# A change to a kernel

A Trainium2 kernel in Tile. Each change is traced through the code before it is run; then its result is given, and at the end why.

## The inputs

From the reference program:

~~~python
D_MODEL = 2048
BATCH = 1
SEQ = 512
DEPTH = 1
GRID_W = 64
CTX_LEN = 256
SSM_WIDTH = D_MODEL // 2
SSM_GROUP = 16
SSM_GROUPS = SSM_WIDTH // SSM_GROUP
SSM_STATE = 64
FFT_WIDTH = D_MODEL - SSM_WIDTH
FFT_GROUPS = 4
FFT_GROUP = FFT_WIDTH // FFT_GROUPS
N_BRANCH = 2
IN_WIDTH = SSM_WIDTH + FFT_WIDTH + N_BRANCH * D_MODEL
D_FF = 4 * D_MODEL
ALPHA = (2 * DEPTH) ** 0.25
BETA = (8 * DEPTH) ** -0.25
LN_EPS = 1e-5
DT_MIN = 1e-3
DT_MAX = 1e-1
POS_BASE = 10000.0
kernel_name = "hybrid_s5_fnet_dit_trunk"
_first_inputs = setup_inputs
_narrow_inputs = setup_inputs
~~~

The reference program's inputs, by name, type and shape:

~~~text
x: float32 [1, 512, 2048]
c: float32 [1, 2048]
ctx: float32 [1, 256, 2048]
c_ctx: float32 [2048]
w_mod: float32 [1, 2048, 12288]
b_mod: float32 [1, 12288]
w_in: float32 [1, 2048, 6144]
lam_re: float32 [1, 2, 64, 64]
lam_im: float32 [1, 2, 64, 64]
log_step: float32 [1, 2, 64]
ssm_b_re: float32 [1, 2, 64, 64, 16]
ssm_b_im: float32 [1, 2, 64, 64, 16]
ssm_c_re: float32 [1, 2, 64, 16, 64]
ssm_c_im: float32 [1, 2, 64, 16, 64]
d_skip: float32 [1, 1024]
w_glu: float32 [1, 1024, 1024]
w_ps: float32 [1, 1024, 2048]
w_pf: float32 [1, 1024, 2048]
w_o: float32 [1, 2048, 2048]
ln1_g: float32 [1, 2048]
ln1_b: float32 [1, 2048]
w_up: float32 [1, 2048, 8192]
w_down: float32 [1, 8192, 2048]
ln2_g: float32 [1, 2048]
ln2_b: float32 [1, 2048]
~~~

## The kernel

This version passes the check below. Parts that the changes do not touch are left out, as marked.

~~~python
import math
import numpy as np
import concourse.bass as bass
import concourse.tile as tile
from concourse import mybir
F32 = mybir.dt.float32
F32R = mybir.dt.float32r
I32 = mybir.dt.int32
AF = mybir.ActivationFunctionType
OP = mybir.AluOpType
D = 2048
T = 512
TC = 256
KT = D // 128
ALPHA = 2.0 ** 0.25
EPS = 1e-5
SL = 8
NJ, NJC = T // SL, TC // SL
NP = NJ + NJC
NDIR = (4, 2, 2, 2, 2, 2, 2, 2)
NF = 5 * NJ
def _consts():
# ... lines 23 to 50 left out
def layout(x, c, ctx, c_ctx, w_mod, b_mod, w_in, lam_re, lam_im, log_step, ssm_b_re, ssm_b_im,
           ssm_c_re, ssm_c_im, d_skip, w_glu, w_ps, w_pf, w_o, ln1_g, ln1_b, w_up, w_down, ln2_g, ln2_b):
    A = lambda v: np.asarray(v)
    C = np.ascontiguousarray
# ... lines 55 to 69 left out
    def narrow(w):
        n = w.shape[1] // 128
        return C(w.reshape(8, 128, n, 128).transpose(2, 1, 0, 3).reshape(n // 2, 2, 128, 1024)
                 .transpose(0, 2, 1, 3)).reshape(n // 2, 128, 2048)
# ... lines 74 to 84 left out
    def par(v):
        s = v.reshape(2, 16, 4, 64).transpose(3, 1, 0, 2).reshape(64, 128)
        p = v.reshape(2, 16, 2, 2, 64).transpose(3, 4, 1, 0, 2).reshape(128, 64)
        return C(np.concatenate([np.concatenate([s, s], 0), p], 1))
    o["lamr"], o["lami"] = par(lr), par(li)
    o["lstp"] = par(np.repeat(ls[:, :, None], 64, 2))
    def bc(a, b):
        v = np.concatenate([a, b], 0)
        return C(v.reshape(128, 2, 16, 4, 16).transpose(2, 0, 1, 3, 4)).reshape(16, 128, 128)
# ... lines 94 to 101 left out
class Stream:
    def __init__(self, nc, raw, hi, lo, nraw, ahead):
        self.nc, self.raw, self.hi, self.lo = nc, raw, hi, lo
        self.nraw, self.ahead = nraw, ahead
        self.units, self.jobs = [], []
        self.loaded, self.njob, self.nload = {}, 0, 0
        self.ready, self.low = [], [nc.vector]
        self.pins = set()
    def add(self, ap, cuts=None):
        u = len(self.units)
        self.units.append(ap)
        if cuts is None:
            w = ap.shape[1] // 2
            cuts = ((0, w), (w, w))
        for c, w in cuts:
            self.jobs.append((u, c, w))
    def plain(self, ap, f, hold=False):
        self.jobs.append((len(self.units), f, hold))
        self.units.append(ap)
    def load(self):
        u = self.nload
        self.nload += 1
        if u in self.loaded:
            return
        ap = self.units[u]
        t = self.raw.tile([128, 2048], F32, name="raw", tag="raw")
        w = ap.shape[-1] * (ap.shape[1] if len(ap.shape) == 3 else 1)
        d = t[:, :w]
        self.nc.sync.dma_start(d if len(ap.shape) == 2 else d.rearrange("p (a b) -> p a b", a=ap.shape[1]), ap)
        self.loaded[u] = t
    def fill(self, n=None):
        cur = self.jobs[self.njob][0] if self.njob < len(self.jobs) else len(self.units)
        while self.nload < min([len(self.units)] + [u + (n or self.nraw) for u in {cur} | self.pins]):
            self.load()
    def step(self):
# ... lines 137 to 141 left out
        else:
            r = self.loaded[u][:, c:c + w]
            h = self.hi.tile([128, 1024], F32R, name="whi", tag="whi")
            l = self.lo.tile([128, 1024], F32R, name="wlo", tag="wlo")
# ... lines 146 to 150 left out
    def pump(self):
        self.fill()
        if self.jobs[self.njob][0] in self.loaded and self.njob < len(self.jobs) and callable(self.jobs[self.njob][1]):
            self.step()
    def prepare(self):
        while self.njob < len(self.jobs) and len(self.ready) < 1 + self.ahead:
            c, hold = self.jobs[self.njob][1:]
            if callable(c) and hold:
                break
            self.step()
    def take(self):
        self.prepare()
        return self.ready.pop(0)
class Slots:
    def __init__(self):
        self.now, self.pe, self.post, self.gens = 0, {}, {}, []
    def later(self, k, f, pe=False):
        (self.pe if pe else self.post).setdefault(self.now + k, []).append(f)
    def gen(self, g, rate):
        f = [g, rate, 0.0]
        self.gens.append(f)
        return f
# ... lines 173 to 191 left out
    def flush(self, *gens):
        while any(g in self.gens for g in gens) or (not gens and (self.pe or self.post or self.gens)):
            self.run()
        if gens:
            self.settle()
    def settle(self):
        while self.pe or self.post:
            self.run()
def trunk(tc, I, out, dbg=None):
    nc = tc.nc
    V, S, G, P, Q = nc.vector, nc.scalar, nc.gpsimd, nc.tensor, nc.sync
    pools = []
    def pool(name, bufs=1, side="left", **k):
        p = tc.tile_pool(name=name, bufs=bufs, side=side, **k)
        h = p.__enter__()
        pools.append(p)
        return h, p
    def close(p):
        pools.remove(p)
        p.__exit__(None, None, None)
    ms = tc.manual_schedule()
    ms.__enter__()
    def show(name, ap):
        if dbg is not None and name in dbg:
            Q.dma_start(dbg[name], ap)
# ... lines 217 to 222 left out
    def mmps(name="mm"):
        return psum.tile([128, 512], F32, name=name, tag="mm", bufs=6)
    def axps(name="ax"):
        return psum.tile([128, 512], F32, name=name, tag="ax", bufs=2)
    def small(pl, w, name, bufs=2, dt=F32):
        return pl.tile([128, w], dt, name=name, tag=name, bufs=bufs)
    def const_in(name, shape):
        t = const.tile(shape, F32, name="c_" + name)
        Q.dma_start(t, I[name])
        return t
# ... lines 233 to 250 left out
    def bstats(z):
        st = const.tile([128, 4, 6], F32, name="bst", tag="bst", bufs=2)
        for k in range(4):
            V.bn_stats(st[:, k], z[:, k * 512:(k + 1) * 512])
        return st
    def moments(*stats):
        n = len(stats)
        mv = const.tile([128, 2, 2], F32, name="bmv", tag="bmv", bufs=2)
        for i, s_ in enumerate(stats):
            V.bn_aggr(mv[:, i], s_.rearrange("p a b -> p (a b)"))
        r = rsqrt(mv[:, :n, 1], n)
        nb = small(const, 2, "bnb")[:, :n]
        V.scalar_tensor_tensor(nb, mv[:, :n, 0], 0.125, r, op0=OP.mult, op1=OP.mult)
        V.tensor_scalar(r, r, -0.125, None, op0=OP.mult)
        m = [(r[:, i:i + 1], nb[:, i:i + 1]) for i in range(n)]
        return m if n > 1 else m[0]
    def mm3(ps, a, b, start, stop):
        (ah, al), (bh, bl) = a, b
        P.matmul(ps, ah, bh, start=start, stop=False)
        P.matmul(ps, ah, bl, start=False, stop=False)
        P.matmul(ps, al, bh, start=False, stop=stop)
    def transposes(src, alloc=axps):
        ps = alloc()
        for k in range(4):
            P.transpose(ps[:, k * 128:(k + 1) * 128], src[:, k * 128:(k + 1) * 128], ident)
        return ps
# ... lines 277 to 288 left out
    uT = uf.tile([128, 8, T], F32, name="uT")
    f1 = uf.tile([128, 2, 2, 256], F32, name="f1")
    st, st_p = pool("start")
    xn2 = st.tile([128, 8, T], F32, name="xn2")
    xnT = lambda k: uT[:, k] if k < 8 else xn2[:, k - 8]
    X = big.tile([128, 8, D], F32, name="X", tag="HM")
# ... lines 295 to 307 left out
    one01 = const.tile([128, 3], F32, name="one01")
# ... lines 309 to 311 left out
    modT = const.tile([128, 96], F32, name="modT")
    modC = const.tile([128, 32], F32, name="modC")
    mt = {}
    def mload(i):
        if i < 32:
            mt[i] = st.tile([128, 2048], F32, name="mraw", tag="mraw", bufs=3)
            Q.dma_start(mt[i], I["wmodh"][i // 4, i % 4])
    W = Stream(nc, rawp, hip, lop, 3, 2)
# ... lines 320 to 323 left out
    cc = const.tile([128, KT, 2], F32, name="cc")
    for i, src in enumerate((cT, ccT)):
        S.activation(cc[:, :, i], src, AF.Sigmoid)
        V.tensor_tensor(cc[:, :, i], cc[:, :, i], src, OP.mult)
# ... lines 328 to 330 left out
    def mstep(acc, w, col, first):
        if first:
            V.tensor_scalar(acc, w, col, None, op0=OP.mult)
        else:
            V.scalar_tensor_tensor(acc, w, col, acc, op0=OP.mult, op1=OP.add)
    class Mod:
        def __init__(self, q):
            self.q, self.ps, self.nd, self.accs = q, None, NDIR[q], []
        def add(self, lhs, rhs, last):
            first = self.ps is None
            if first:
                self.ps = axps("cols")
            P.matmul(self.ps[:2], lhs, rhs, start=first, stop=last)
        def unit(self, r):
# ... lines 345 to 348 left out
            for k in range(4):
# ... lines 350 to 354 left out
                if kt == 0:
                    self.accs = [st.tile([128, 512], F32, name=n, tag=n, bufs=2) for n in ("macl", "macc")]
# ... lines 357 to 359 left out
        def finish(self):
            for i, a in enumerate(self.accs):
                self.add(one01[:, i:i + 2], a, i == 1)
            self.row = st.tile([2, 512], F32, name="mrow", tag="mrow", bufs=1)
            S.activation(self.row, self.ps[:2], AF.Copy)
        def cols(self):
            ps = axps("mcol")
            for j in range(4):
                P.transpose(ps[:, 2 * j:2 * j + 2], self.row[:, j * 128:(j + 1) * 128], ident[:2, :2])
            pv = ps[:, :8].rearrange("p (s k v) -> p s k v", s=2, v=2)
            for i, dst in enumerate((modT, modC)):
                for s_ in range(2):
                    o = 16 * s_ + 2 * self.q
                    V.tensor_tensor(dst[:, o:o + 2], pv[:, s_, :, i], bmodT[:, o:o + 2], OP.add)
    def features(q):
        hs = []
        for k in (2 * q, 2 * q + 1):
            h = st.tile([128, T], F32, name="hr", tag="hr", bufs=2)
            S.activation(h, xnT(k), AF.Identity, scale=modT[:, 16 + k:17 + k], bias=modT[:, k:k + 1])
            S.activation(HM[:, 0, k], h, AF.Copy)
            hs.append(h)
        for k, h in zip((2 * q, 2 * q + 1), hs):
            V.tensor_tensor(HM[:, 1, k], h, HM[:, 0, k], OP.subtract)
    def part(q, i):
        wh, wl = W.take()
        for t in range(3):
            for kk in range(2):
                k = 2 * q + kk
                c = (2 * t + kk) * 128
                mm3(keep[3 * i + t], (wh[:, c:c + 128], wl[:, c:c + 128]), (HM[:, 0, k], HM[:, 1, k]), k == 0, k == KT - 1)
    md = Mod(0)
    pos = {}
    def xpos(tt):
        for c in range(2):
            pos[tt, c] = ps = mmps()
            P.matmul(ps, psel[:64, tt * 128:(tt + 1) * 128], ptab[:64, c * 512:(c + 1) * 512], start=True, stop=True)
# ... lines 396 to 409 left out
    def xturn(tt, both):
        for k4 in range(4):
            ps = transposes(xts[tt][:, k4 * 512:(k4 + 1) * 512], mmps)
            dst = (uT if k4 < 2 else xn2)[:, 4 * (k4 % 2):4 * (k4 % 2) + 4, tt * 128:(tt + 1) * 128]
            if both and k4 % 2:
                V.tensor_copy(dst, ps.rearrange("p (a b) -> p a b", a=4))
            else:
                S.activation(dst, ps.rearrange("p (a b) -> p a b", a=4), AF.Copy)
# ... lines 418 to 433 left out
    HM = big.tile([128, 2, KT, T], F32R, name="h", tag="HM")
# ... lines 435 to 462 left out
    sl = Slots()
    later = sl.later
    macc = {}
    def mod_units():
        for c in range(2, 6):
            for s_ in range(4):
                for r in range(4):
                    yield I["wmod"][c - 2, s_, r], lambda raw, u, c=c, s_=s_, r=r: mod_unit(raw, c, s_, r)
    def mod_unit(raw, c, s_, r):
        if r == 0:
            macc[0] = const.tile([128, 512], F32, name="macc", tag="macc", bufs=2)
# ... lines 474 to 478 left out
        def row():
            ps = axps()
            P.transpose(ps[:16, :128], modT[:, 16 * c:16 * c + 16], ident)
            def post():
                t = const.tile([16, 128], F32, name="mrow")
                S.activation(t, ps[:16, :128], AF.Copy)
                Q.dma_start(dM[c // 4], t)
            later(0, post)
        def pe():
            ps = axps()
            for j in range(4):
                P.matmul(ps[:, j:j + 1], acc[:, j * 128:(j + 1) * 128], ones, start=True, stop=True)
            later(0, lambda: V.tensor_tensor(modT[:, o:o + 4], ps[:, :4], bmodT[:, o:o + 4], OP.add))
            if c in (2, 5) and s_ == 3:
                later(2, row, pe=True)
        if r == 3:
            later(3, pe, pe=True)
    mu = mod_units()
    def queue(units, nmod=0):
        done = 0
        for i, (ap, cuts) in enumerate(units):
            W.add(ap, cuts)
            while done < (i + 1) * nmod // len(units):
                W.plain(*next(mu))
                done += 1
    whole = lambda n, us: [(I[n][u], None) for u in us]
    def product(nh, rhs, kts, n=T):
        ps = mmps()
        per = kts // nh
        for h in range(nh):
            wh, wl = W.take()
            def body():
                for k in range(per):
                    kt = h * per + k
                    mm3(ps[:, :n], (wh[:, k * 128:(k + 1) * 128], wl[:, k * 128:(k + 1) * 128]), rhs(kt),
                        kt == 0, kt == kts - 1)
            sl.run(body)
        return ps
    hrhs = lambda k: (HM[:, 0, k], HM[:, 1, k])
    ff, ff_p = pool("fft", side="left")
    CTt = ff.tile([128, 4, NF], F32, name="ctt")
    STt = ff.tile([128, 4, NF], F32, name="stt")
    Q.dma_start(CTt, I["ct"].rearrange("p (a b) -> p a b", a=4))
    Q.dma_start(STt, I["st"].rearrange("p (a b) -> p a b", a=4))
    NQ = ff.tile([128, 4, 128], F32, name="NQ")
    G.memset(NQ, 0.0)
    MIR = slice(255, 63, -1)
    NM = T - NF
    queue(whole("wi", range(2)), 2)
    for m in range(2):
        ps = product(2, hrhs, KT)
        later(0, lambda ps=ps, m=m: S.activation(uT[:, 6 + m], ps, AF.Copy))
    sl.settle()
    def context(tt):
        def f(raw, u):
            W.pins.add(u)
            r, nb = moments(bstats(raw))
            S.activation(raw, raw, AF.Identity, scale=r, bias=nb)
            def pe(k4):
                ps = transposes(raw[:, k4 * 512:(k4 + 1) * 512])
                if k4 == 3:
                    W.pins.remove(u)
                later(0, lambda: S.activation(xcT[:, 4 * k4:4 * k4 + 4, tt * 128:(tt + 1) * 128],
                                              ps.rearrange("p (a b) -> p a b", a=4), AF.Copy))
            for k4 in range(4):
                later(2 + k4 // 2, lambda k4=k4: pe(k4), pe=True)
        return f
    def cfeatures():
        for k in range(KT):
            t = cw.tile([128, TC], F32, name="hcr", tag="hcr", bufs=2)
            V.tensor_scalar(t, xcT[:, k], modC[:, 16 + k:17 + k], modC[:, k:k + 1], op0=OP.mult, op1=OP.add)
            S.activation(hc[:, 0, k], t, AF.Copy)
            V.tensor_tensor(hc[:, 1, k], t, hc[:, 0, k], OP.subtract)
            if k % 2:
                yield
# ... lines 554 to 565 left out
    def step1(g):
        XY = ff.tile([128, 4, 2, 128], F32, name="XY", tag="XY", bufs=2)
# ... lines 568 to 580 left out
    def step2(g, XY):
# ... lines 582 to 585 left out
        def evac():
            At = ff.tile([128, NF], F32, name="At", tag="At", bufs=1)
            S.activation(At, pa[:, :NF], AF.Copy)
            for i, (op, po) in enumerate(((OP.subtract, OP.add), (OP.add, OP.subtract))):
                r = ff.tile([128, T], F32, name="fr", tag="fr", bufs=2)
                V.tensor_tensor(r[:, NM:], At, pb[:, :NF], op)
                V.tensor_tensor(r[:, :NM], At[:, MIR], pb[:, MIR], po)
                Q.dma_start(pfs[2 * g + i], r)
        evac()
    box = {}
    def piece(g):
        nxt = step1(g + 1) if g < 3 else None
        step2(g, box.pop(g))
        box[g + 1] = nxt
    def last():
        pn = mmps()
        for tt in range(4):
            P.matmul(pn[:, :NF], NQ[:, tt], CTt[:, tt], start=tt == 0, stop=tt == 3)
        nqr = ff.tile([128, T], F32, name="nqr", tag="fr", bufs=2)
        S.activation(nqr[:, NM:], pn[:, :NF], AF.Copy)
        S.activation(nqr[:, :NM], pn[:, MIR], AF.Copy)
        for g in range(4):
            Q.dma_start(pfs[2 * g + 1, 32 * g:32 * g + 1], nqr[32 * g:32 * g + 1])
# ... lines 609 to 618 left out
    xcT = cx.tile([128, KT, TC], F32, name="xcT")
    hc = cx.tile([128, 2, KT, TC], F32R, name="hc")
    prmp, prm_p = pool("prm", side="right")
    prm = {n: prmp.tile([128, w], F32, name="f_" + n) for n, w in
# ... lines 623 to 625 left out
    def fexp(x, n):
        w = x.shape[1]
        mk = lambda nm, dt=F32: pp_.tile([128, w], dt, name=nm, tag=nm, bufs=1)
        k, r, p, i = mk("e_k"), mk("e_r"), mk("e_p"), mk("e_i", I32)
        o = pp_.tile([128, w], F32, name=n, tag=n, bufs=1)
        V.tensor_scalar(o, x, -110.0, 95.0, op0=OP.max, op1=OP.min)
        V.tensor_scalar(k, o, 1.0 / math.log(2.0), 12582912.0, op0=OP.mult, op1=OP.add)
        V.tensor_scalar(k, k, -12582912.0, None, op0=OP.add)
# ... lines 634 to 648 left out
    def cmul(eng, ore, oim, ar, ai, br, bi, t):
        eng.tensor_tensor(ore, ar, br, OP.mult)
        eng.tensor_tensor(t, ai, bi, OP.mult)
        eng.tensor_tensor(ore, ore, t, OP.subtract)
        eng.tensor_tensor(oim, ar, bi, OP.mult)
        eng.tensor_tensor(t, ai, br, OP.mult)
        eng.tensor_tensor(oim, oim, t, OP.add)
    def params():
        mk = lambda nm, w=192, tag=None: pp_.tile([128, w], F32, name=nm, tag=tag or nm, bufs=1)
# ... lines 658 to 660 left out
        pwt = pp_.tile([128, 16, 2, 72], F32, name="pwt")
# ... lines 662 to 673 left out
        for cc in (-6.28125, -1.93500518798828125e-3, -3.019915981956753e-7):
            V.scalar_tensor_tensor(an, k, cc, an, op0=OP.mult, op1=OP.add)
        V.tensor_scalar(an, an, 3.1415925, -3.1415925, op0=OP.min, op1=OP.max)
        S.activation(si, an, AF.Sin)
        S.activation(k, an, AF.Abs)
# ... lines 679 to 707 left out
        tp = pp_.tile([128, 16, 8, 4], F32, name="pw_t")
# ... lines 709 to 736 left out
    for m in range(8):
        ps = product(2, hrhs, KT)
        def evac(ps=ps, m=m):
            u = cw.tile([128, T], F32, name="usl", tag="usl", bufs=2)
            S.activation(u, ps, AF.Copy)
            S.dma_start(dUl[m], u)
        later(0, evac)
        if m == 4:
            fcf = sl.gen(cfeatures(), 1.5)
    sl.flush(fcf)
    W.low = [G]
    for m in range(8):
        ps = product(2, lambda k: (hc[:, 0, k], hc[:, 1, k]), KT, TC)
        def evac(ps=ps, m=m):
            u = cw.tile([128, T], F32, name="usl", tag="usl", bufs=2)
            S.activation(u[:, :TC], ps[:, :TC], AF.Copy)
            S.dma_start(dUc[m], u[:, :TC])
        later(0, evac)
    W.low = [V]
    sl.flush(fpar)
# ... lines 757 to 760 left out
    dsk = ss.tile([16, 64], F32, name="dsk")
    i16 = ss.tile([16, 16], F32, name="i16")
    Q.dma_start(dsk, I["dsk"])
    Q.dma_start(i16, I["i16"])
    def stages(gb, base):
        b, hh = divmod(gb, 2)
        g0 = 4 * gb
        o = {}
        at_ = lambda k, f, pe=False: later(max(base + k + 1, 0), f, pe)
        def load():
            o["bcs"] = ss.tile([128, 4, 2, 4, 16], F32, name="bcs", tag="bcs", bufs=1)
            Q.dma_start(o["bcs"].rearrange("p a b c d -> p (a b c d)"), I["bc"][gb])
            pk = ss.tile([128, 2, 72], F32, name="pkb", tag="pkb", bufs=3)
            Q.dma_start(pk, dPw[:, gb])
            for i, n in enumerate(("pr", "pi")):
                o[n] = pk[:, i].rearrange("p (d g n) -> p d g n", d=2, n=9)
            for n, t in prm.items():
                w = t.shape[1] // 16
                o[n] = t[:, w * gb:w * (gb + 1)].rearrange("p (d x) -> p d x", d=2)
        def loadu():
            U = o["U"] = ss.tile([128, 4, NP], F32, name="Ut", tag="Ut", bufs=3)
            for dst, src, n in ((U[:, :, :NJ], dUl, NJ), (U[:, :, NJ:], dUc, NJC)):
                Q.dma_start(dst, bass.AP(tensor=src.tensor, offset=src.offset + (b * 128 + 64 * hh) * SL * n,
                                         ap=[[n, 128], [16 * SL * n, 4], [1, n]]))
        def fbt():
            B1, B2, C1, C2 = (o["bcs"][:, i] for i in range(4))
            bt = o["bt"] = ss.tile([128, 2, 2, 4, 16], F32, name="bt", tag="bt", bufs=3)
            x1 = o["x1"] = ss.tile([128, 2, 2, 4, 16], F32, name="x1", tag="x1", bufs=2)
            t = ss.tile([128, 2, 4, 16], F32, name="btt", tag="btt", bufs=1)
            par = lambda n: o[n][:, :, :, None].to_broadcast([128, 2, 4, 16])
            V.tensor_tensor(bt[:, 0], par("cr"), B1, OP.mult)
            V.tensor_tensor(t, par("cis"), B2, OP.mult)
            V.tensor_tensor(bt[:, 0], bt[:, 0], t, OP.add)
            V.tensor_tensor(bt[:, 1], par("ncr"), B2, OP.mult)
            V.tensor_tensor(t, par("nci"), B1, OP.mult)
            V.tensor_tensor(bt[:, 1], bt[:, 1], t, OP.add)
            S.activation(x1[:, 0], C1, AF.Copy, scale=sgn)
            S.activation(x1[:, 1], C2, AF.Copy)
        def wop(e, dst, n, i, d):
            a = o[n][:, d]
            a = a[:, :, 0:SL] if d == 0 else a[:, :, 1:SL + 1]
            e.tensor_tensor(dst.rearrange("p g (c s) -> p g c s", s=SL),
                            a[:, :, None, :].to_broadcast([128, 4, 16, SL]),
                            o["bt"][:, i, d][:, :, :, None].to_broadcast([128, 4, 16, SL]), OP.mult)
        def vop(e, dst, n, i, d):
            e.tensor_tensor(dst.rearrange("p g (n c) -> p g n c", c=16),
                            o[n][:, d][:, :, :, None].to_broadcast([128, 4, 9, 16]),
                            o["x1"][:, i, d][:, :, None, :].to_broadcast([128, 4, 9, 16]), OP.mult)
        def wpool():
            o["wa"] = [ss.tile([128, 4, 128], F32, name="wa", tag="wa", bufs=3) for _ in range(2)]
            for d in range(2):
                wop(G, o["wa"][d], "pr", 0, d)
        def wdve(d):
            t = ss.tile([128, 4, 144], F32, name="tb", tag="tb", bufs=1)
            wop(V, t[:, :, :128], "pi", 1, d)
            V.tensor_tensor(o["wa"][d], o["wa"][d], t[:, :, :128], OP.add)
        def wtr(d):
            ps = axps()
            for g in range(4):
                P.transpose(ps[:, g * 128:(g + 1) * 128], o["wa"][d][:, g], ident)
            if d == 0:
                o["Wt"] = ss.tile([128, 2, 4, 128], F32, name="Wt", tag="Wt", bufs=1)
            later(0, lambda: S.activation(o["Wt"][:, d], ps.rearrange("p (a b) -> p a b", a=4), AF.Copy))
        def vpool():
            o["Vt"] = ss.tile([128, 2, 4, 144], F32, name="Vt", tag="Vt", bufs=3)
            for d in range(2):
                vop(G, o["Vt"][:, d], "pr", 0, d)
        def vdve(d):
            t = ss.tile([128, 4, 144], F32, name="tbv", tag="tb", bufs=1)
            vop(V, t, "pi", 1, d)
            V.tensor_tensor(o["Vt"][:, d], o["Vt"][:, d], t, OP.subtract)
        def pmat(h):
            if h == 0:
                o["Ps"] = ss.tile([16, 4, 240], F32, name="Ps", tag="Ps", bufs=1)
                o["ds"] = ss.tile([16, 4, 16], F32, name="ds", tag="ds", bufs=1)
            Ps, ds = o["Ps"], o["ds"]
            ps = axps()
            for i in range(2):
                g = 2 * h + i
                P.matmul(ps[:16, i * 256:i * 256 + 128], o["bt"][:, 0, 0, g], o["Vt"][:, 0, g, 0:128], start=True, stop=True)
                P.matmul(ps[:16, i * 256 + 128:i * 256 + 256], o["bt"][:, 0, 1, g], o["Vt"][:, 1, g, 16:144], start=True, stop=True)
            pv = ps[:16].rearrange("p (g d n) -> p g d n", g=2, d=2)
            def post():
                gs = slice(2 * h, 2 * h + 2)
                S.activation(Ps[:, gs, 112:240], pv[:, :, 0], AF.Copy)
                S.activation(Ps[:, gs, 0:112], pv[:, :, 1, 0:112], AF.Copy)
                V.tensor_tensor(ds[:, gs], i16[:, None, :].to_broadcast([16, 2, 16]),
                                dsk[:, g0 + 2 * h:g0 + 2 * h + 2, None].to_broadcast([16, 2, 16]), OP.mult)
                V.tensor_tensor(ds[:, gs], ds[:, gs], pv[:, :, 1, 112:128], OP.add)
                V.tensor_tensor(Ps[:, gs, 112:128], Ps[:, gs, 112:128], ds[:, gs], OP.add)
            later(0, post)
        def pstore():
            S.dma_start(dP[gb], o["Ps"].rearrange("p a b -> p (a b)"))
        def tload():
            o["Tt"] = ss.tile([128, 4, 128], F32, name="Tt", tag="Tt", bufs=1)
            for g in range(4):
                Q.dma_start(o["Tt"][:, g], bass.AP(tensor=dP.tensor, offset=dP.offset + gb * 16 * 960 + g * 240,
                                                   ap=[[960, 16], [16, SL], [1, 128]]))
        def etab(part):
            dg = lambda t: t.rearrange("p (d g) n -> p d g n", d=2)
            if part == 0:
                o["Er"] = ss.tile([128, 4, NP], F32, name="Er", tag="Er", bufs=2)
                o["Ei"] = ss.tile([128, 4, NP], F32, name="Ei", tag="Ei", bufs=2)
                G.memset(o["Er"][:, :, 0:1], 1.0)
                G.memset(o["Ei"][:, :, 0:1], 0.0)
                G.tensor_copy(dg(o["Er"])[:, :, :, 1], o["c8"])
                G.tensor_copy(dg(o["Ei"])[:, :, :, 1], o["s8"])
            Er, Ei = o["Er"], o["Ei"]
            Et = ss.tile([128, 4, 32], F32, name="Et", tag="Et", bufs=1)
            for n in ((2, 4, 8, 16), (32,), (64,))[part]:
                h = n // 2
                cmul(G, Er[:, :, n:n + 1], Ei[:, :, n:n + 1], Er[:, :, h:h + 1], Ei[:, :, h:h + 1],
                     Er[:, :, h:h + 1], Ei[:, :, h:h + 1], Et[:, :, 0:1])
                w = min(n, NP - n) - 1
                br, bi = (e[:, :, n:n + 1].to_broadcast([128, 4, w]) for e in (Er, Ei))
                cmul(G, Er[:, :, n + 1:n + 1 + w], Ei[:, :, n + 1:n + 1 + w], Er[:, :, 1:1 + w], Ei[:, :, 1:1 + w],
                     br, bi, Et[:, :, :w])
        def drive(d):
            ps = axps()
            for g in range(4):
                P.matmul(ps[:, g * NP:(g + 1) * NP], o["Wt"][:, d, g], o["U"][:, g], start=True, stop=True)
            pv = ps[:, :4 * NP].rearrange("p (a b n) -> p a b n", a=2, b=2)
            if d == 0:
                o["re"] = ss.tile([128, 2, 2, NP], F32, name="re", tag="re", bufs=2)
                o["im"] = ss.tile([128, 2, 2, NP], F32, name="im", tag="im", bufs=2)
            def post():
                for i, n in ((0, "re"), (1, "im")):
                    for par in range(2):
                        src = pv[64 * i:64 * i + 64, :, par]
                        dst = o[n][64 * par:64 * par + 64, d]
                        if d == 0:
                            S.activation(dst[:, :, NJC:], src[:, :, :NJ], AF.Copy)
                            S.activation(dst[:, :, :NJC], src[:, :, NJ:], AF.Copy)
                        else:
                            S.activation(dst, src[:, :, ::-1], AF.Copy)
            later(0, post)
        fl = lambda t: t.rearrange("p d g n -> p (d g) n")
        def rot(i):
            re, im = fl(o["re"]), fl(o["im"])
            n = ("vr", "vi")[i]
            v = o[n] = ss.tile([128, 4, NP], F32, name=n, tag=n, bufs=1)
            t = ss.tile([128, 4, NP], F32, name="vt", tag="vt", bufs=1)
            x, y, op = ((re, im, OP.add), (im, re, OP.subtract))[i]
            V.tensor_tensor(v, x, o["Er"], OP.mult)
            V.tensor_tensor(t, y, o["Ei"], OP.mult)
            V.tensor_tensor(v, v, t, op)
        def scan():
            for n, v in (("re", "vr"), ("im", "vi")):
                h = fl(o[n])
                for k in range(4):
                    V.tensor_tensor_scan(h[:, k], o["r8"][:, k // 2, k % 2:k % 2 + 1].to_broadcast([128, NP]),
                                         o[v][:, k], 0.0, OP.mult, OP.add)
        def back(i):
            s_ = slice(NJC - 1, NP - 1)
            hr, hi = fl(o["re"]), fl(o["im"])
            if i == 0:
                o["Hs"] = ss.tile([128, 2, 4, NJ], F32, name="Hs", tag="Hs", bufs=1)
            pa, pb, op = ((hr, hi, OP.subtract), (hi, hr, OP.add))[i]
            v = ss.tile([128, 4, NP], F32, name="bv", tag=("vr", "vi")[i], bufs=1)
            t = ss.tile([128, 4, NP], F32, name="bt_", tag="vt", bufs=1)
            V.tensor_tensor(v[:, :, :NJ], pa[:, :, s_], o["Er"][:, :, s_], OP.mult)
            V.tensor_tensor(t[:, :, :NJ], pb[:, :, s_], o["Ei"][:, :, s_], OP.mult)
            for par in range(2):
                p_ = slice(64 * par, 64 * par + 64)
                for d in range(2):
                    o_ = o["Hs"][64 * i:64 * i + 64, d].rearrange("p (a b) n -> p a b n", b=2)[:, :, par]
                    if d == 1:
                        o_ = o_[:, :, ::-1]
                    V.tensor_tensor(o_, v[p_, 2 * d:2 * d + 2, :NJ], t[p_, 2 * d:2 * d + 2, :NJ], op)
        def readout():
            ps = axps()
            for g in range(4):
                y = ps[:, g * NJ:(g + 1) * NJ]
                P.matmul(y, o["Tt"][:, g], o["U"][:, g, :NJ], start=True, stop=False)
                P.matmul(y, o["Vt"][:, 0, g, 16:144], o["Hs"][:, 0, g], start=False, stop=False)
                P.matmul(y, o["Vt"][:, 1, g, 0:128], o["Hs"][:, 1, g], start=False, stop=True)
            def post():
                Y = ss.tile([128, 4 * NJ], F32, name="Y", tag="Y", bufs=1)
                S.activation(Y, ps[:, :4 * NJ], AF.Copy)
                S.dma_start(bass.AP(tensor=dY.tensor, offset=dY.offset + gb * 4 * 8192, ap=[[NJ, 128], [8192, 4], [1, NJ]]),
                            Y.rearrange("p (g j) -> p g j", g=4))
            later(0, post)
        def yload():
            o["yT"] = ss.tile([128, SL, NJ], F32, name="yT", tag="yT", bufs=1)
            for g in range(8):
                Q.dma_start(o["yT"][16 * g:16 * g + 16],
                            bass.AP(tensor=dY.tensor, offset=dY.offset + (8 * b + g) * 8192,
                                    ap=[[NJ, 16], [16 * NJ, SL], [1, NJ]]))
        def gelu(i):
            y = o["yT"][:, ::-1]
            if i == 0:
                o["yv"] = ss.tile([128, SL, NJ], F32, name="yv", tag="yv", bufs=1)
            v = o["yv"]
            if i == 0:
                S.activation(v, y, AF.Square)
                S.activation(v, v, AF.Copy, scale=0.044715, bias=1.0)
            elif i == 1:
                V.tensor_tensor(v, v, y, OP.mult)
            elif i == 2:
                S.activation(v, v, AF.Tanh, scale=math.sqrt(2.0 / math.pi))
            elif i == 3:
                V.scalar_tensor_tensor(v, v, 1.0, y, op0=OP.add, op1=OP.mult)
            elif i == 4:
                S.activation(v, v, AF.Copy, scale=0.5)
                S.dma_start(dG[b], v.rearrange("p a b -> p (a b)"))
        for k, f, *a in ((-3, load), (0, fbt), (1, wpool), (2, vpool), (2, wdve, 0), (3, wdve, 1),
                         (3, etab, 0), (4, etab, 1), (5, etab, 2), (4, vdve, 0), (5, vdve, 1), (4, loadu),
                         (8, rot, 0), (9, rot, 1), (9, scan), (9, pstore), (10, tload), (10, back, 0), (11, back, 1)):
            at_(k, lambda f=f, a=a: f(*a))
        for k, f, *a in ((4, wtr, 0), (5, wtr, 1), (6, drive, 0), (7, drive, 1), (7, pmat, 0), (8, pmat, 1),
                         (13, readout)):
            at_(k, lambda f=f, a=a: f(*a), pe=True)
        if hh == 1:
            at_(14, yload)
            for i, k in enumerate((16, 17, 17, 18, 18)):
                at_(k, lambda i=i: gelu(i))
    for gb in range(16):
        stages(gb, 4 * gb)
    for m in range(32):
        ps = product(2, hrhs, KT)
        def evac(ps=ps, m=m):
            t = sp.tile([128, 512], F32, name="sg", tag="sp", bufs=2)
            S.activation(t, ps, AF.Sigmoid)
            S.dma_start(sgs[m], t)
        later(0, evac)
    def fparts(i):
        def f(raw, u):
            for k in range(4 * i, 4 * i + 4):
                r = raw[:, (k % 4) * 512:(k % 4 + 1) * 512]
                S.activation(HM[:, 0, k], r, AF.Copy)
                V.tensor_tensor(HM[:, 1, k], r, HM[:, 0, k], OP.subtract)
        return f
    for i in range(2):
        W.plain(pfs[4 * i:4 * i + 4].rearrange("k p t -> p k t"), fparts(i), hold=True)
    queue(whole("wpf", range(1, 7)) + [(I["wpf"][7][:, :1024], ((0, 1024),))])
    queue(whole("wglu", range(4)), 4)
    queue([(I["wpf"][7][:, 1024:], ((0, 1024),))])
    queue(whole("wps", range(8)), 8)
    queue(whole("wo", range(16)), 4)
    queue(whole("wo", range(16)))
    for _ in range(2):
        W.pump()
    def gparts(b):
        t = sp.tile([128, 512], F32, name="gtl", tag="sp", bufs=2)
        Q.dma_start(t, dG[b])
        def split():
            S.activation(HM[:, 0, 8 + b], t, AF.Copy)
            V.tensor_tensor(HM[:, 1, 8 + b], t, HM[:, 0, 8 + b], OP.subtract)
        return split
    for b in range(6):
        later(2 * b, lambda b=b: later(2, gparts(b)))
    def pf(m, pl):
        sf = pl.tile([128, 512], F32, name="sfl", tag="pfl", bufs=2)
        Q.dma_start(sf, sgs[m])
        ps = product(1, hrhs, 8)
        def evac():
            V.tensor_tensor(sf, sf, ps, OP.mult)
            later(0, lambda: S.dma_start(mfs[m], sf))
        later(0, evac)
    for m in range(15):
        pf(m, sp)
    sl.settle()
    for f in [gparts(b) for b in (6, 7)]:
        f()
    close(sp_p)
    close(prm_p)
    close(ss_p)
    W.ahead = 3
    gl, gl_p = pool("glu", side="left")
    ys = gl.tile([128, 2, 8, T], F32R, name="ys")
    sp, sp_p = pool("merge", side="right")
    for m in range(8):
        gt = sp.tile([128, 512], F32, name="gt", tag="gt", bufs=2)
        Q.dma_start(gt, dG[m])
        ps = product(1, lambda k: hrhs(8 + k), 8)
        def evac(ps=ps, m=m, gt=gt):
            t = sp.tile([128, 512], F32, name="gs", tag="sgt", bufs=3)
            S.activation(t, ps, AF.Sigmoid)
            V.tensor_tensor(t, t, gt, OP.mult)
            S.activation(ys[:, 0, m], t, AF.Copy)
            V.tensor_tensor(ys[:, 1, m], t, ys[:, 0, m], OP.subtract)
        evac()
    pf(15, sp)
    show("ys", raw32(ys[:, 0]))
    for m in range(16):
        sgt = sp.tile([128, 512], F32, name="sgt", tag="sgt", bufs=3)
        mft = sp.tile([128, 512], F32, name="mft", tag="mft", bufs=3)
        Q.dma_start(sgt, sgs[16 + m])
        Q.dma_start(mft, mfs[m])
        ps = product(1, lambda k: (ys[:, 0, k], ys[:, 1, k]), 8)
        def evac(ps=ps, m=m, sgt=sgt, mft=mft):
            V.tensor_tensor(sgt, sgt, ps, OP.mult)
            V.tensor_tensor(sgt, sgt, mft, OP.add)
            S.activation(HM[:, 0, m], sgt, AF.Copy)
            V.tensor_tensor(HM[:, 1, m], sgt, HM[:, 0, m], OP.subtract)
        if m < 15:
            later(0, evac)
        else:
            evac()
    sl.settle()
    close(sp_p)
    close(gl_p)
    show("mg", raw32(HM[:, 0]))
    zp, zp_p = pool("z", side="left")
    Z = zp.tile([128, 4, D], F32, name="Z")
    stt = zp.tile([128, 4, 4, 6], F32, name="stt")
    lnp, lnp_p = pool("ln", side="right")
    wo, wo_p = pool("wo", side="right")
    m2 = wo.tile([128, D], F32, name="m2")
    Q.dma_start(m2, dM[0:1].rearrange("o a b -> o (a b)").to_broadcast([128, D]))
    def wo_block(cb, tts):
        cs = slice(cb * 512, (cb + 1) * 512)
        pss = {tt: mmps() for tt in tts}
        xp = {}
        def fetch(tt):
            x = xp[tt] = wo.tile([128, 512], F32, name="xr", tag="xr", bufs=4)
            Q.dma_start(x, I["x"][tt * 128:(tt + 1) * 128, cs])
            t = wo.tile([128, 512], F32, name="pos", tag="pos", bufs=2)
            Q.dma_start(t, I["posr"][:, cs] if cb < 2 else
                        I["posc"][tt * 128:(tt + 1) * 128, cb * 512 - 1024:cb * 512 - 512])
            G.tensor_tensor(x, x, t, OP.add)
        for hf in range(8):
            wh, wl = W.take()
            if hf % 2 == 1 and hf // 2 < len(tts):
                fetch(tts[hf // 2])
            def body():
                for tt in tts:
                    ts = slice(tt * 128, (tt + 1) * 128)
                    for k in range(2):
                        kt = 2 * hf + k
                        mm3(pss[tt], (HM[:, 0, kt, ts], HM[:, 1, kt, ts]),
                            (wh[:, k * 512:(k + 1) * 512], wl[:, k * 512:(k + 1) * 512]), kt == 0, kt == KT - 1)
            sl.run(body)
        def evac(tt):
            V.tensor_tensor(Z[:, tt, cs], pss[tt], m2[:, cs], OP.mult)
            V.scalar_tensor_tensor(Z[:, tt, cs], xp[tt], ALPHA, Z[:, tt, cs], op0=OP.mult, op1=OP.add)
            V.bn_stats(stt[:, tt, cb], Z[:, tt, cs])
        for i, tt in enumerate(tts):
            later(i // 2, lambda tt=tt: evac(tt))
    def norms(tts):
        quad = lambda c: slice(c * 512, (c + 1) * 512)
        ms_ = moments(*[stt[:, tt] for tt in tts])
        st2 = [const.tile([128, 4, 6], F32, name="bst", tag="bst", bufs=2) for _ in tts]
        yield
        for tt, (r, nb) in zip(tts, ms_):
            for h in range(2):
                z = Z[:, tt, h * 1024:(h + 1) * 1024]
                S.activation(z, z, AF.Identity, scale=r, bias=nb)
            yield
        gb = {}
        def fetch(c):
            for n in ("g1", "b1"):
                gb[n, c] = lnp.tile([128, 512], F32, name="gb", tag="gb", bufs=4)
                Q.dma_start(gb[n, c], I[n][:, quad(c)].to_broadcast([128, 512]))
        fetch(0)
        for c in range(6):
            if c < 3:
                fetch(c + 1)
            for i, tt in enumerate(tts):
                if c < 4:
                    V.tensor_tensor(Z[:, tt, quad(c)], Z[:, tt, quad(c)], gb["g1", c], OP.mult)
                    G.tensor_tensor(Z[:, tt, quad(c)], Z[:, tt, quad(c)], gb["b1", c], OP.add)
                if c > 1:
                    V.bn_stats(st2[i][:, c - 2], Z[:, tt, quad(c - 2)])
                yield
        ms_ = moments(*st2)
        yield
        for tt, (r, nb) in zip(tts, ms_):
            ts = slice(tt * 128, (tt + 1) * 128)
            for k4 in range(4):
                n2 = const.tile([128, 512], F32, name="n2", tag="macc", bufs=2)
                S.activation(n2, Z[:, tt, quad(k4)], AF.Identity, scale=r, bias=nb)
                def pe(k4=k4, n2=n2, ts=ts):
                    ps = transposes(n2)
                    def post():
                        hr = lnp.tile([128, 4, 128], F32, name="hr2", tag="hr2", bufs=2)
                        for k in range(4):
                            kt = 4 * k4 + k
                            S.activation(hr[:, k], ps[:, k * 128:(k + 1) * 128], AF.Identity,
                                         scale=modT[:, 64 + kt:65 + kt], bias=modT[:, 48 + kt:49 + kt])
                        d = [HM[:, i, 4 * k4:4 * k4 + 4, ts] for i in range(2)]
                        S.activation(d[0], hr, AF.Copy)
                        V.tensor_tensor(d[1], hr, d[0], OP.subtract)
                    later(0, post)
                later(2, pe, pe=True)
                yield
            Q.dma_start(dX[tt], Z[:, tt])
    for b in range(8):
        queue(whole("wup", range(8 * b, 8 * b + 8)), 2 if 0 < b < 5 else 0)
        if b < 7:
            queue(whole("wdn", range(8 * b, 8 * b + 8)), 2 if 0 < b < 5 else 0)
            if b == 0:
                queue(whole("wup", range(8)))
                queue(whole("wdn", range(8)))
        else:
            queue(whole("wdn", range(56, 64)))
            queue([(I["wdn"][56 + u], None if u % 2 == 0 else ((0, 1024),)) for u in range(8)])
            ulast = len(W.units)
            queue([(I["wdn"][56 + u][:, 1024:], ((0, 1024),)) for u in range(1, 8, 2)])
    for cb in range(4):
        wo_block(cb, (0, 1))
    sl.settle()
    W.low = [V, G]
    fa = sl.gen(norms((0, 1)), 0.8)
    for cb in range(4):
        wo_block(cb, (2, 3))
    sl.flush(fa)
    close(wo_p)
    ml, ml_p = pool("mlp", side="left")
    at = {}
    def up(m, t0, t1):
        n = t1 - t0
        ps = product(2, lambda k: (HM[:, 0, k, t0:t1], HM[:, 1, k, t0:t1]), KT, n)
        def evac():
            if t0 == 0:
                at[m] = (ml.tile([128, T], F32R, name="ah", tag="ah", bufs=8),
                         ml.tile([128, T], F32R, name="al", tag="al", bufs=8))
            ah, al = at[m]
            r = ml.tile([128, T], F32, name="rl", tag="rl", bufs=2)
            S.activation(r[:, :n], ps[:, :n], AF.Relu)
            V.tensor_tensor(r[:, :n], r[:, :n], r[:, :n], OP.mult)
            S.activation(ah[:, t0:t1], r[:, :n], AF.Copy)
            V.tensor_tensor(al[:, t0:t1], r[:, :n], ah[:, t0:t1], OP.subtract)
        return evac
    def down(tts, hfs, pss):
        for hf in hfs:
            wh, wl = W.take()
            def body():
                for tt in tts:
                    ts = slice(tt * 128, (tt + 1) * 128)
                    for k in range(2):
                        kt = 2 * hf + k
                        mm3(pss[tt], (at[kt][0][:, ts], at[kt][1][:, ts]),
                            (wh[:, k * 512:(k + 1) * 512], wl[:, k * 512:(k + 1) * 512]),
                            hf == hfs[0] and k == 0, hf == hfs[-1] and k == 1)
            sl.run(body)
    def plus(ps, tt, cb, first):
        z = Z[:, tt, cb * 512:(cb + 1) * 512]
        if first:
            S.activation(z, ps, AF.Copy)
        else:
            V.tensor_tensor(z, z, ps, OP.add)
    fb = sl.gen(norms((2, 3)), 1)
    for tts in ((0, 1), (2, 3)):
        for m in range(8):
            ev = up(m, 128 * tts[0], 128 * tts[0] + 256)
            later(0, ev) if m < 7 else ev()
        for cb in range(4):
            pss = {tt: mmps() for tt in tts}
            down(tts, range(4), pss)
            for i, tt in enumerate(tts):
                later(i, lambda ps=pss[tt], tt=tt, cb=cb: plus(ps, tt, cb, True))
        if tts[0] == 0:
            sl.flush(fb)
            close(lnp_p)
            W.low = [V]
    m5p, m5p_p = pool("m5", side="right")
    m5 = m5p.tile([128, D], F32, name="m5")
    def residual():
        for cb in range(4):
            cs = slice(cb * 512, (cb + 1) * 512)
            for tt in range(4):
                x1 = m5p.tile([128, 512], F32, name="x1", tag="x1", bufs=1)
                Q.dma_start(x1, dX[tt, :, cs])
                yield
                V.tensor_tensor(Z[:, tt, cs], Z[:, tt, cs], m5[:, cs], OP.mult)
                V.scalar_tensor_tensor(Z[:, tt, cs], x1, ALPHA, Z[:, tt, cs], op0=OP.mult, op1=OP.add)
        yield
    fr = None
    for blk in range(1, 7):
        for m in range(8):
            ev = up(m, 0, T)
            later(0, ev) if m < 7 else ev()
        if blk == 6:
            Q.dma_start(m5, dM[1:2].rearrange("o a b -> o (a b)").to_broadcast([128, D]))
# ... lines 1236 to 1240 left out
    for m in range(8):
        ev = up(m, 0, T)
        later(0, ev) if m < 7 else ev()
        if m == 0:
            fr = sl.gen(residual(), 1.5)
    sl.flush(fr)
    F = big.tile([128, 8, D], F32, name="F", tag="HM")
# ... lines 1248 to 1254 left out
    def accum(ps, tt, cb, stats):
        cs = slice(cb * 512, (cb + 1) * 512)
        t = ml.tile([128, 512], F32, name="dt", tag="rl", bufs=2)
        V.tensor_tensor(t, ps, m5[:, cs], OP.mult)
        V.tensor_tensor(Z[:, tt, cs], Z[:, tt, cs], t, OP.add)
        if stats:
            V.bn_stats(stt[:, tt, cb], Z[:, tt, cs])
    def final(tt, w, engines):
        r, nb = moments(stt[:, tt])
        yield
        for c, e in zip(range(0, D, w), engines):
            z = Z[:, tt, c:c + w]
            S.activation(z, z, AF.Identity, scale=r, bias=nb)
            if w == 1024:
                yield
            e.tensor_tensor(z, z, F[:, 0, c:c + w], OP.mult)
            e.tensor_tensor(z, z, F[:, 1, c:c + w], OP.add)
            yield
            Q.dma_start(out[tt * 128:(tt + 1) * 128, c:c + w], z)
    for cb in range(4):
        pss = {tt: mmps() for tt in (0, 1)}
        down((0, 1), range(4), pss)
        for tt in (0, 1):
            later(tt, lambda ps=pss[tt], tt=tt, cb=cb: accum(ps, tt, cb, True))
    def finals():
        yield
        for tt in (0, 1):
            yield from final(tt, 1024, (V, G))
    W.low = [G, V]
    ff_ = sl.gen(finals(), 1)
    for cb in range(4):
        pss = {tt: mmps() for tt in (2, 3)}
        down((2, 3), range(3), pss)
        for tt in (2, 3):
            later(tt - 2, lambda ps=pss[tt], tt=tt, cb=cb: accum(ps, tt, cb, False))
    ws = [W.take() for _ in range(4)]
    sl.flush(ff_)
# ... lines 1292 to 1318 left out
def kernel(**inputs):
# ... lines 1320 to 1323 left out
    aps = {n[3:]: nc.dram_tensor(n, a.shape, mybir.dt.from_np(a.dtype), kind="ExternalInput").ap()
           for n, a in arrays.items()}
    out = nc.dram_tensor("out", (T, D), F32, kind="ExternalOutput").ap()
# ... lines 1327 to 1332 left out
~~~

## The check

Each version is built for the chip and then run in the instruction-level simulator with its race detector on. The run must end, and the outputs must be finite and agree with the reference within bounds. A version can fail by a data race, a semaphore race, a deadlock, NaN or inf, wrong values, a read of memory that it has not written, or a refusal by the build. The simulator fills memory that was never written with NaN and refuses most reads of bytes that still belong to an earlier tile. Tile gives a tile its slot at its first write; tiles of one tag take their slots in the order in which the code first writes them, while other ready work may be reordered; a deadlock over slots is found when the kernel is built.

## Change 1, to the kernel above

~~~diff
--- before.py
+++ after.py
@@ -972,7 +972,7 @@
             at_(k, lambda f=f, a=a: f(*a), pe=True)
         if hh == 1:
             at_(14, yload)
-            for i, k in enumerate((16, 17, 17, 18, 18)):
+            for i, k in enumerate((15, 16, 16, 17, 17)):
                 at_(k, lambda i=i: gelu(i))
     for gb in range(16):
         stages(gb, 4 * gb)
@@ -1007,8 +1007,8 @@
             S.activation(HM[:, 0, 8 + b], t, AF.Copy)
             V.tensor_tensor(HM[:, 1, 8 + b], t, HM[:, 0, 8 + b], OP.subtract)
         return split
-    for b in range(6):
-        later(2 * b, lambda b=b: later(2, gparts(b)))
+    for b in range(8):
+        later(min(2 * b, 13), lambda b=b: later(2, gparts(b)))
     def pf(m, pl):
         sf = pl.tile([128, 512], F32, name="sfl", tag="pfl", bufs=2)
         Q.dma_start(sf, sgs[m])
@@ -1020,8 +1020,6 @@
     for m in range(15):
         pf(m, sp)
     sl.settle()
-    for f in [gparts(b) for b in (6, 7)]:
-        f()
     close(sp_p)
     close(prm_p)
     close(ss_p)
~~~

### Trace

1. The diff, hunk by hunk.
 - Hunk 1: the five `gelu` steps of each odd `gb` move from k = 16, 17, 17, 18, 18 to 15, 16, 16, 17, 17. They touch `yT` and `yv` (one buffer each) and DRAM `dG[b]`.
 - Hunk 2: `gparts(b)` is scheduled for all eight b at offset `min(2 * b, 13)`, with its split two slots later. It touches tag "sp" (two buffers), `dG[b]` and `HM[:, :, 8 + b]`.
 - Hunk 3: the two direct `gparts` calls for b = 6, 7 after `sl.settle()` are removed. What went with them is their place after every pending slot.

2. The slot clock. `later` files work at `self.now + k`. All sixteen `stages(gb, 4 * gb)` calls come before the 32 sigmoid products with no `sl.run` between, so they share one base N0. Each of the 32 products calls `sl.run(body)` twice (`product(2, hrhs, KT)`), giving 64 slots. `queue`, `W.plain` and `W.pump` call no `run`. The body of `run` is left out; one slot per call is taken from the printed use of `now` as a slot counter. The `gparts` loop then starts at N0+64. The fifteen `pf` products use one slot each, N0+64 to N0+78.

3. Does the earlier gelu still follow its data? For b = 0, `gb` = 1, base 4: `readout` is at 4+13+1 = 18, `yload` at 19, `gelu(0)` at 20, `gelu(1)` and `gelu(2)` at 21, `gelu(3)` and `gelu(4)` at 22. For the last, base 60: readout 74, yload 75, gelu 76, 77, 77, 78, 78. Each step's code follows its predecessor's, and same-slot pairs are filed in index order. `yT` and `yv` are next written 8 slots later, after the final `S.dma_start(dG[b], ...)`. This closes on program order plus Tile's tracked dependencies.

4. Who writes `dG[b]` before `Q.dma_start(t, dG[b])`? The write for b sits at base 4(2b+1) plus 18, which is 8b+22. The read sits at 64 + min(2b, 13), because the lambda calls `gparts(b)` in that slot and only the split waits two more.
 - b = 0: write 22, read 64.
 - b = 3: write 46, read 70.
 - b = 5: write 62, read 74.
 - b = 6: write 70, read 76.
 - b = 7: write 78, read 64+13 = 77.
 For b = 7 the read is emitted one slot before the write.

5. Could b = 7 be rescued by an offset? Both schedules are filed outside `run`, relative to `now`, and the difference between their bases is the 64 calls of step 2, so a common convention of incrementing before or after does not alter the gap. The old code wrote b = 7 at slot 79 and read it only after `sl.settle()`. The new code loads it at 77. Tile takes dependencies from the order of the code, so a later write can wait for this earlier load, but the load cannot be made to wait for that write. No other printed line writes `dG[7]`.

6. What the load carries. `dG[7]` holds bytes never written, which the simulator fills with NaN. The split at slot 79 runs in `settle` and copies the tile with `S.activation(HM[:, 0, 8 + b], t, AF.Copy)`, then subtracts into `HM[:, 1, 15]`. The GLU product reads `hrhs(8 + k)` for k = 0..7, so `HM[:, :, 15]` enters every one of its eight results. Unless a finiteness check stops the run first, NaN passes through the contraction into `ys`, then into merge and output. The later `gt` loads of `dG[m]` are after the write and do not mend `HM`.

7. Slots of tag "sp". The last `sg` is written at slot 63. Loads for b = 5, 6, 7 come at 74, 76, 77; splits at 76, 78, 79. The load for 6 needs the slot of 4, whose split is in slot 74; the load for 7 needs the slot of 5, whose split is in slot 76. Two buffers suffice, so no cycle of slots arises.

8. `HM` overwrites. The sigmoid products that read all sixteen k tiles are issued by slot 63. The `pf` products read `hrhs` with kts = 8, so k = 0..7 only. Writing 8..15 during `pf` conflicts with none of them. The last split is issued before `close(sp_p)`, since `settle` drains it.

9. Weighing. Buffers, pool lifetimes and engine legality close. The fault is the read of `dG[7]` at 77 against its write at 78, present on every schedule because it lies in code order. The run should reach its end or a finiteness check with NaN coming from never-written DRAM. A direct report of an unwritten read is the second possibility; the forecast is NaN.

Verdict before the run: it produces NaN or inf (chance of passing: 6 in 100).

### Result

The version produced NaN or inf.

~~~text
NonfiniteError: d_g_85 has 65536 nan elements, 100%
~~~

## Trying a fix

Steps 4 to 6 found this fault. `d_g_85` is likely the buffer behind `dG`; its 65536 nan elements, 100%, match one 128 by 512 load, `dG[7]`. A repair must emit that load after the store in slot 78, and only `min(2 * b, 13)` places it earlier.

~~~diff
--- before.py
+++ after.py
@@ -1009,5 +1009,5 @@
         return split
     for b in range(8):
-        later(min(2 * b, 13), lambda b=b: later(2, gparts(b)))
+        later(2 * b + b // 7, lambda b=b: later(2, gparts(b)))
     def pf(m, pl):
         sf = pl.tile([128, 512], F32, name="sfl", tag="pfl", bufs=2)
~~~

Offsets 0 to 12 stay for b = 0 to 6, and b = 7 gets 15: its load falls in slot 79 after the write in 78, its split in 81. `sl.settle()` drains both before `close(sp_p)`. The "sp" buffer it needs was b = 5's, split in slot 76. The left-out `run` must pass the empty slot 80, and the earlier gelu steps could still hide a second fault; both risks look small. Chance of passing: 93 in 100.

The patched version passed the check.

The run confirms that the patch cures the fault in the simulator; it was not run on a chip. `dG[7]` is now loaded in slot 79, behind the store, and all eight loads stay in the schedule. Against the failing version only b = 7 moves: its load from slot 77 to 79, behind the fifteenth `pf` product's slot 78, and its split from 79 to 81. What slot 80 holds, and how it is passed, rests on the left-out `run` and on other left-out lines. The earlier gelu steps were tested only together with the rest.

## Why change 1 failed

The deciding rule is Tile's: dependencies follow program order, so a store written later can wait for an earlier load, but the load cannot wait for that store. A chip would be harmed too: the load would bring in whatever bytes the memory held, and they would feed the GLU product. Before the change, `gparts(7)` ran only after `sl.settle()`, which had drained every pending store.

The trace in hindsight. The forecast was right, and step 4 decided it. Step 5 then showed that a shift of base cannot rescue the load. Step 2's one slot per call rests on the left-out `run`. One detail is false: step 7's "The last `sg` is written at slot 63". That last evacuation is filed by `later(0, evac)` after its product's final `sl.run`, at the same `now` as the load for b = 0 that step 4 puts in slot 64, so it falls in slot 64 too, filed ahead of that load; step 7's count for loads 6 and 7 does not depend on it. The result settles the open choice in step 9: it is a non-finite report, not a refused read.

To carry over. When a load from a DRAM scratch tensor is moved from after a drain into a slot schedule, compute the store's slot and the load's slot for every index, and check that each store is emitted before its load; here only the last index fails.
